# HGRN2 output norm on the transfer quads: square sums folded onto 64 partitions, high and low parts stacked in one operand, and the norm steps rescheduled

A Trainium2 kernel in raw Bass, reviewed for correctness before it was run.

## The reference

~~~python
import math
import jax, jax.numpy as jnp
from jax import lax
import numpy as np
D_MODEL = 1024
BATCH = 1
SEQ = 512
DEPTH = 2
N_MIXERS = 2
EXPAND = 2
D_INNER = EXPAND * D_MODEL
EPS = 1e-6
HG_DK = 128
HG_HEADS = D_INNER // HG_DK
HG_DV = D_INNER // HG_HEADS
HG_CHUNK = 32
ATT_HEAD_DIM = 128
ATT_HEADS = D_INNER // ATT_HEAD_DIM
DILATED_GROUPS = ((128, 1), (512, 4), (2048, 16))
N_GROUPS = len(DILATED_GROUPS)
ATT_BLOCK = 128
N_BUCKETS = 32
MAX_DISTANCE = 2048
N_A = (DEPTH + 1) // 2
N_B = DEPTH // 2
ATT_IN_COLS = (3 * N_GROUPS + 1) * D_INNER
HG_IN_COLS = 4 * D_INNER
kernel_name = "hgrn2_dilated_swa_interleaved_hybrid"
def rmsnorm(x, g):
    xf = x.astype(jnp.float32)
    y = xf * lax.rsqrt(jnp.mean(xf * xf, axis=-1, keepdims=True) + EPS)
    return (y * g.astype(jnp.float32)).astype(x.dtype)
def proj_cols(u, w, start, width):
    return u @ w[:, start:start + width]
def hgrn2_mixer(u, w_in, lb, norm_g, w_out):
    B, S, _ = u.shape
    W = D_INNER
    q = proj_cols(u, w_in, 0, W)
    f_pre = proj_cols(u, w_in, W, W)
    i_in = proj_cols(u, w_in, 2 * W, W)
    gate = proj_cols(u, w_in, 3 * W, W)
    f = lb + (1.0 - lb) * jax.nn.sigmoid(f_pre.astype(jnp.float32))
    log_f = jnp.log(f)
    k = 1.0 - f
    n_chunks = S // HG_CHUNK
    def chunks(t):
        t = t.astype(jnp.float32).reshape(B, n_chunks, HG_CHUNK, HG_HEADS, -1)
        return t.transpose(1, 0, 3, 2, 4)
    causal = jnp.tril(jnp.ones((HG_CHUNK, HG_CHUNK), dtype=bool))
    def step(state, xs):
        q_c, k_c, lf_c, v_c = xs
        b = jnp.cumsum(lf_c, axis=2)
        b_last = b[:, :, -1:, :]
        q_dec = q_c * jnp.exp(b)
        scores = jnp.einsum('bhcd,bhsd->bhcs', q_dec, k_c * jnp.exp(-b))
        scores = jnp.where(causal, scores, 0.0)
        o = (jnp.einsum('bhcs,bhse->bhce', scores, v_c)
             + jnp.einsum('bhcd,bhde->bhce', q_dec, state))
        state = (jnp.exp(b_last[:, :, 0, :])[..., None] * state
                 + jnp.einsum('bhcd,bhce->bhde', k_c * jnp.exp(b_last - b), v_c))
        return state, o
    s0 = jnp.zeros((B, HG_HEADS, HG_DK, HG_DV), jnp.float32)
    _, o = lax.scan(step, s0, (chunks(q), chunks(k), chunks(log_f), chunks(i_in)))
    o = o.transpose(1, 0, 3, 2, 4).reshape(B, S, HG_HEADS, HG_DV)
    o = o * lax.rsqrt(jnp.mean(o * o, axis=-1, keepdims=True) + EPS)
    o = o.reshape(B, S, D_INNER) * norm_g.astype(jnp.float32)
    y = o * jax.nn.silu(gate.astype(jnp.float32))
    return y.astype(u.dtype) @ w_out
def t5_bucket(dist):
    max_exact = N_BUCKETS // 2
    df = jnp.maximum(dist, 1).astype(jnp.float32)
    large = max_exact + (jnp.log(df / max_exact) / math.log(MAX_DISTANCE / max_exact)
                         * (N_BUCKETS - max_exact)).astype(jnp.int32)
    large = jnp.minimum(large, N_BUCKETS - 1)
    return jnp.where(dist < max_exact, dist, large)
def dilated_group(q, k, v, bias_table, window, dilation):
    B, S, H, E = q.shape
    d = dilation
    L = S // d
    n_blk = -(-L // ATT_BLOCK)
    Lp = n_blk * ATT_BLOCK
    sub_window = window // d
    def by_residue(t):
        t = t.reshape(B, L, d, H, E).transpose(0, 2, 1, 3, 4)
        return jnp.pad(t, ((0, 0), (0, 0), (0, Lp - L), (0, 0), (0, 0)))
    def banded(t):
        t = jnp.pad(t, ((0, 0), (0, 0), (ATT_BLOCK, 0), (0, 0), (0, 0)))
        t = t.reshape(B, d, n_blk + 1, ATT_BLOCK, H, E)
        return jnp.concatenate([t[:, :, :-1], t[:, :, 1:]], axis=3)
    qb = by_residue(q).reshape(B, d, n_blk, ATT_BLOCK, H, E)
    kb = banded(by_residue(k))
    vb = banded(by_residue(v))
    a = jnp.arange(ATT_BLOCK)[:, None]
    c = jnp.arange(2 * ATT_BLOCK)[None, :]
    rel = ATT_BLOCK + a - c
    band = (rel >= 0) & (rel <= sub_window)
    kpos = (jnp.arange(n_blk)[:, None, None] - 1) * ATT_BLOCK + c[None]
    mask = band[None] & (kpos >= 0)
    bucket = t5_bucket(jnp.maximum(rel, 0) * d)
    bias = bias_table[bucket].astype(jnp.float32).transpose(2, 0, 1)
    s = jnp.einsum('brnqhe,brnkhe->brnhqk', qb, kb,
                   preferred_element_type=jnp.float32) * (E ** -0.5) + bias
    s = jnp.where(mask[None, None, :, None], s, -1e30)
    m = jnp.max(s, axis=-1, keepdims=True)
    p = jnp.exp(s - m)
    den = jnp.sum(p, axis=-1)
    o = jnp.einsum('brnhqk,brnkhe->brnqhe', p, vb.astype(jnp.float32))
    o = o / den.transpose(0, 1, 2, 4, 3)[..., None]
    lse = (m[..., 0] + jnp.log(den)).transpose(0, 1, 2, 4, 3)
    o = o.reshape(B, d, Lp, H, E)[:, :, :L].transpose(0, 2, 1, 3, 4).reshape(B, S, H, E)
    lse = lse.reshape(B, d, Lp, H)[:, :, :L].transpose(0, 2, 1, 3).reshape(B, S, H)
    return o, lse
def dilated_attention_mixer(u, w_in, rel_bias, w_out):
    B, S, _ = u.shape
    W = D_INNER
    outs, lses = [], []
    for g, (window, dilation) in enumerate(DILATED_GROUPS):
        base = 3 * g * W
        q = proj_cols(u, w_in, base, W).reshape(B, S, ATT_HEADS, ATT_HEAD_DIM)
        k = proj_cols(u, w_in, base + W, W).reshape(B, S, ATT_HEADS, ATT_HEAD_DIM)
        v = proj_cols(u, w_in, base + 2 * W, W).reshape(B, S, ATT_HEADS, ATT_HEAD_DIM)
        table = rel_bias[:, g * ATT_HEADS:(g + 1) * ATT_HEADS]
        o, lse = dilated_group(q, k, v, table, window, dilation)
        outs.append(o)
        lses.append(lse)
    wts = jax.nn.softmax(jnp.stack(lses, axis=0), axis=0)
    o = jnp.einsum('gbsh,gbshe->bshe', wts, jnp.stack(outs, axis=0)).reshape(B, S, W)
    gate = proj_cols(u, w_in, 3 * N_GROUPS * W, W)
    y = o * jax.nn.silu(gate.astype(jnp.float32))
    return y.astype(u.dtype) @ w_out
def setup_inputs(seed: int = 0) -> dict:
    key = jax.random.key(seed)
    ks = jax.random.split(key, 10)
    f32 = jnp.float32
    x = jax.random.normal(ks[0], (BATCH, SEQ, D_MODEL), f32)
    ln_g = 1.0 + 0.02 * jax.random.normal(ks[1], (DEPTH, D_MODEL), f32)
    hg_w_in = jax.random.normal(ks[2], (N_A, D_MODEL, HG_IN_COLS), f32) * D_MODEL ** -0.5
    hg_lb_logits = 0.1 * jax.random.normal(ks[3], (DEPTH + 1, D_INNER), f32)
    hg_norm_g = 1.0 + 0.02 * jax.random.normal(ks[4], (N_A, D_INNER), f32)
    hg_w_out = jax.random.normal(ks[5], (N_A, D_INNER, D_MODEL), f32) * D_INNER ** -0.5
    att_w_in = jax.random.normal(ks[6], (N_B, D_MODEL, ATT_IN_COLS), f32) * D_MODEL ** -0.5
    att_w_out = jax.random.normal(ks[7], (N_B, D_INNER, D_MODEL), f32) * D_INNER ** -0.5
    rel_bias = 0.2 * jax.random.normal(ks[8], (N_BUCKETS, N_GROUPS * ATT_HEADS), f32)
    final_g = 1.0 + 0.02 * jax.random.normal(ks[9], (D_MODEL,), f32)
    return {"x": x, "ln_g": ln_g, "hg_w_in": hg_w_in, "hg_lb_logits": hg_lb_logits,
            "hg_norm_g": hg_norm_g, "hg_w_out": hg_w_out, "att_w_in": att_w_in,
            "att_w_out": att_w_out, "rel_bias": rel_bias, "final_g": final_g}
def reference(x, ln_g, hg_w_in, hg_lb_logits, hg_norm_g, hg_w_out, att_w_in, att_w_out,
              rel_bias, final_g):
    lower_bounds = jnp.cumsum(jax.nn.softmax(hg_lb_logits.astype(jnp.float32), axis=0), axis=0)
    h = x
    for i in range(DEPTH):
        u = rmsnorm(h, ln_g[i])
        j = i // N_MIXERS
        if i % N_MIXERS == 0:
            y = hgrn2_mixer(u, hg_w_in[j], lower_bounds[i], hg_norm_g[j], hg_w_out[j])
        else:
            y = dilated_attention_mixer(u, att_w_in[j], rel_bias, att_w_out[j])
        h = h + y.astype(h.dtype)
    return rmsnorm(h, final_g)
_drawn_inputs = setup_inputs
def setup_inputs(seed=0):
    import zlib
    import numpy as np
    out = dict(_drawn_inputs(seed))
    spreads = {}
    factors = {}
    for name, (base, spread) in spreads.items():
        noise = np.random.default_rng([zlib.crc32(name.encode()), seed]).standard_normal(out[name].shape)
        drawn = base * np.exp(spread * noise) if base else spread * noise
        out[name] = __import__('jax').numpy.asarray(drawn.astype(out[name].dtype))
    for name, factor in factors.items():
        out[name] = (out[name] * factor).astype(out[name].dtype)
    return out
~~~

## The kernel before

This version passed the check below.

Parts that the change does not touch are left out, as marked.

~~~python
import itertools
from contextlib import ExitStack
import numpy as np
import concourse.bass as bass
from concourse import mybir
F32 = mybir.dt.float32
F32R = mybir.dt.float32r
ALU = mybir.AluOpType
ACT = mybir.ActivationFunctionType
AX = mybir.AxisListType
ds = bass.ds
P = 128
S = 512
D = 1024
W = 2048
KT = D // P
H = W // P
HQ = 4
NQ = H // HQ
ST = S // P
CH = 32
NC = P // CH
GROUPS = 3
RES = 4
BUCKETS = 32
EPS = 1e-6
QSCALE = float(P) ** -0.5
MASKED = -1e30
LN_MAX = 2.0 ** 63
SLOTS = 4
TW = 1024
BANKS = 3
EXT = 384
class Layer:
    def __init__(self, tile0, event0, value0, per_head, groups):
        self.value0 = value0
        self.per_head, self.groups = per_head, groups
# ... lines 38 to 66 left out
HG = Layer(0, 0, 0, 3, 1)
AT = Layer(HG.tiles, HG.events, 3 * NQ * HG.groups, 7, GROUPS)
HG_COLS = (1 * W, 0 * W, 3 * W)
AT_COLS = (0, W, 6 * W, 7 * W, 3 * W, 4 * W, 9 * W)
HG_VALUE = (2 * W,)
AT_VALUE = (2 * W, 5 * W, 8 * W)
IN_LOOP = (2, 0, 1)
F_, Q_, G_ = 0, 1, 2
Q0, K0, Q2, K2, Q1, K1, GA = range(7)
LINKS_HG = 4 * 5
LINKS_AT = 4 * 8
CLASSES = 4
MEM = P // CLASSES
PAIR = P + MEM
STEPS = P // (CLASSES * RES)
TILES = [(0, 0)] + [(b, c) for b in range(1, ST) for c in (b - 1, b)] + [(r, g) for g in (1, 2) for r in range(RES)]
NATURAL = 2 * ST - 1
TURNED = NATURAL + RES
BATCHES = [range(i, min(i + 4, TURNED)) for i in range(0, TURNED, 4)]
def program(nc, x, ln_g, hg_w_in, hg_lb, hg_norm, hg_w_out, at_w_in, at_w_out, rel_bias, final_g,
            consts, classes, relmask, out):
    ctx = ExitStack()
    with ctx:
        def sb(name, shape, dt=F32):
            return ctx.enter_context(nc.sbuf_tensor(name, shape, dt))
        def sem(name):
            return ctx.enter_context(nc.semaphore(name))
# ... lines 94 to 97 left out
        ext_dram = nc.dram_tensor("ext_rows", [GROUPS, H, EXT], F32, kind="Internal").ap()
        bias_dram = nc.dram_tensor("bias_tiles", [H, P, 4 * P], F32, kind="Internal").ap()
        nat_dram = nc.dram_tensor("natural_stats", [2, S], F32, kind="Internal").ap()
        res_dram = nc.dram_tensor("residue_stats", [2, S], F32, kind="Internal").ap()
# ... lines 102 to 106 left out
        ones = sb("ones", [P, P])
        ones_r = sb("ones_r", [P, P], F32R)
        u = {"hi": sb("u_hi", [P, KT, S], F32R), "lo": sb("u_lo", [P, KT, S], F32R)}
        hT = sb("hT", [P, KT, S])
        raw = sb("raw", [P, SLOTS, TW])
        w = {"hi": sb("w_hi", [P, SLOTS, TW], F32R), "lo": sb("w_lo", [P, SLOTS, TW], F32R)}
        y = {"hi": sb("y_hi", [P, HQ, S], F32R), "lo": sb("y_lo", [P, HQ, S], F32R)}
        v_sb = [sb(f"v{g}", [P, ST, S]) for g in range(GROUPS)]
        y_f = sb("y_f", [P, S])
        eg = sb("eg", [P, S])
        sg = sb("sg", [P, S])
        tmp = sb("tmp", [P, 2, S])
        osq_hi, osq_lo = sb("osq_hi", [P, S], F32R), sb("osq_lo", [P, S], F32R)
        osq = {"hi": osq_hi[:, :], "lo": osq_lo[:, :]}
        rstd = sb("rstd", [P, S])
        rows = sb("rows", [P, 10, S])
        ef, fg, kk, lnf, bb, eb, enb, kend, turned_row, sT = [rows[:, i, :] for i in range(10)]
        turned_keys = turned_row[:, 0:(ST - 1) * P].rearrange("p (q b n) -> p q b n", q=NC, n=CH)
        sq_sum = rows[:, 0, :]
        qx = sb("qx", [P, ST, NC + 1, NC, CH])
        aft = sb("aft", [P, S])
        kT = sb("kT", [P, ST - 1, P])
        keys_of = lambda b: kT[:, b, :]
        state = sb("state", [P, ST - 1, P])
# ... lines 131 to 165 left out
        proj = [ctx.enter_context(nc.psum_tensor(f"proj{i}", [P, S], F32)) for i in range(BANKS)]
        inner = [ctx.enter_context(nc.psum_tensor(f"inner{i}", [P, S], F32)) for i in range(5)]
# ... lines 168 to 174 left out
        bank_free = [sem(f"bank_free{i}") for i in range(BANKS)]
        def sems(names):
            return [sem(n) for n in names.split()]
        ones_ready, ones_r_ready, eps_ready, x_T, x_copied = sems("ones_ready ones_r_ready eps_ready x_T x_copied")
# ... lines 179 to 182 left out
        sp_met, pool_met = sems("sp_met pool_met")
        hi_ready, w_ready, value_tile_done, proj_done = sems("hi_ready w_ready value_tile_done proj_done")
        raw_hi_ready, raw_ready = sems("raw_hi_ready raw_ready")
        sq_ready, sq_added, feature_sums = sems("sq_ready sq_added feature_sums")
        rcol_step, rcol_ready, rstd_step = sems("rcol_step rcol_ready rstd_step")
        rstd_ready, u_made, u_hi_ready, u_ready = sems("rstd_ready u_made u_hi_ready u_ready")
        link_hg, link_at = sems("link_hg link_at")
        sigf_bounded, sigf_step, sigf_ready = sems("sigf_bounded sigf_step sigf_ready")
        sigma_bounded, sigma_step, sigma_ready = sems("sigma_bounded sigma_step sigma_ready")
        f_ready, lnf_ready, b_ready, eb_ready = sems("f_ready lnf_ready b_ready eb_ready")
        q_ready, keys_ready, scores_done, sT_ready = sems("q_ready keys_ready scores_done sT_ready")
        kend_ready = sem("kend_ready")
        keys_turned, keys_kept, keys_low, keys_high = sems("keys_turned keys_kept keys_low keys_high")
        kT_done, kT_ready, U_done, state_ready = sems("kT_done kT_ready U_done state_ready")
        squared, osq_hi_ready, osq_ready = sems("squared osq_hi_ready osq_ready")
        osum_done, orstd_step, orstd_ready = sems("osum_done orstd_step orstd_ready")
        O_done, y_made, y_hi_ready, y_ready = sems("O_done y_made y_hi_ready y_ready")
        nat_done, res_done, nat_logits = sems("nat_done res_done nat_logits")
        res_logits, nat_probs, res_probs, bias_used = sems("res_logits nat_probs res_probs bias_used")
        stat_a, stat_b, merge_in, merge_exp = sems("stat_a stat_b merge_in merge_exp")
        scaled, T_done, T_even, T_odd = sems("scaled T_done T_even T_odd")
        spread_out = sem("spread_out")
        blocks_turned, pT_moved = sems("blocks_turned pT_moved")
        r_moved = [sem(f"r_moved{s}") for s in range(ST)]
        v_moved = [sem(f"v_moved{s}") for s in range(ST)]
        v_turned = [sem(f"v_turned{i}") for i in range(2)]
        fin_T, fin_base, fin_sq, fin_step, fin_rstd, fin_ready = sems("fin_T fin_base fin_sq fin_step fin_rstd fin_ready")
        fin_gained, fin_scaled = sems("fin_gained fin_scaled")
        bias_loaded = [sem("bias_n_loaded"), sem("bias_r_loaded")]
        out_stored = [sem(f"out_stored{i}") for i in range(2 * ST)]
        def head(q, h):
            return q * HQ + h
        def by_transfer(last):
            return not last
        def square_of(transfer):
            return tmp[:, 0, :] if transfer else enb[:, :]
        STRIPS = [(c, i) for c in range(NC) for i in range(NC) if c != i]
        BY_POOL = 6
        def move_strips(eng, strips, moved):
            for c, i in strips:
                eng.dma_start(kT[c * CH:(c + 1) * CH, :, i * CH:(i + 1) * CH],
                              turned_keys[i * CH:(i + 1) * CH, c, :, :]).then_inc(moved, 16)
        def own_keys(g):
            return g - (H - HQ) + 1
        def quads(eng, body):
            with eng.Fori(0, NQ - 1) as q:
                body(q, False)
            body(NQ - 1, True)
        def wait_turn(eng, met, signal, value):
            eng.wait_ge(signal, value)
# ... lines 233 to 268 left out
        def _(sp):
# ... lines 270 to 279 left out
            def load_after(layer, q, n, last):
                number, slot, _ = layer.tile(q, n)
# ... lines 282 to 311 left out
            with nc.allow_non_contiguous_dma("bias table with the heads on partitions"):
                sp.dma_start(relb_sb, rel_bias.rearrange("b (g h) -> h (b g)", g=GROUPS)).then_inc(const_loaded[5], 16)
            for layer in (HG, AT):
                for n in range(layer.pro):
                    load_after(layer, None, n, False)
                def body(q, last):
                    for n in range(layer.quad_tiles(last)):
                        load_after(layer, q, n, last)
                        h = (n - SLOTS) // HG.per_head
                        if layer is HG and n - SLOTS == h * HG.per_head and 0 <= h < HQ and by_transfer(last):
                            wait_turn(sp, sp_met, keys_turned, head(q, h) + 1)
                            move_strips(sp, STRIPS[BY_POOL:], keys_high)
                quads(sp, body)
            sp.wait_ge(O_done, 2 * H)
            sp.dma_start(fg_bc, final_g.rearrange("(a d) -> a d", a=1).broadcast_to([P, D])).then_inc(const_loaded[0], 16)
            own = [i for i in range(2 * ST) if i != 2 * ST - 2]
            for n, i in enumerate(own):
                sp.wait_ge(fin_ready, n + 1)
                sp.dma_start(out_v[i // 2, :, (i % 2) * S:(i % 2 + 1) * S], nat[i // 2][:, i % 2, :])\
# ... lines 331 to 335 left out
        def _(pool):
# ... lines 337 to 352 left out
            def add_bias(some):
                for g, bucket, first, count in some:
                    run = slice(g * EXT + first, g * EXT + first + count)
                    ins = nc.gpsimd.tensor_scalar(ext_sb[:, run], ext_sb[:, run],
                                                  relb_sb[:, bucket * GROUPS + g:bucket * GROUPS + g + 1], None, ALU.add)
                return ins
            add_bias(runs[:len(runs) // 2])
            turn_chunks(None)
            def move_keys(q, h):
                wait_turn(pool, pool_met, keys_turned, head(q, h) + 1)
                move_strips(pool, STRIPS[:BY_POOL], keys_low)
            def hg_body(q, last):
                for h in range(HQ):
                    if by_transfer(last):
                        move_keys(q, h)
                if not last:
                    turn_chunks(q)
            quads(pool, hg_body)
            add_bias(runs[len(runs) // 2:]).then_inc(ext_ready, 1)
            pool.wait_ge(ext_ready, 1)
            pool.dma_start(ext_dram.rearrange("g h e -> h g e"),
                           ext_sb.rearrange("h (g e) -> h g e", g=GROUPS)).then_inc(ext_stored, 16)
            pool.wait_ge(ext_stored, 16)
            pool.dma_start(bias_dram[:, :, 0:2 * P], bass.AP(ext_dram.tensor, P - 1, [[EXT, H], [-1, P], [1, 2 * P]]))\
                .then_inc(bias_stored, 16)
            for c in range(CLASSES):
                own = slice(c * MEM, (c + 1) * MEM)
                pool.dma_start(bias_dram[:, own, 2 * P:3 * P],
                               bass.AP(ext_dram.tensor, H * EXT + 2 * P - 1 - c, [[EXT, H], [-CLASSES, MEM], [1, P]]))\
# ... lines 382 to 411 left out
            def body(q, last):
# ... lines 413 to 419 left out
                if not last:
                    move_blocks(q, HQ - 1)
                    wait_turn(pool, pool_met, O_done, H + head(q, HQ - 1) + 1)
                    move_classes(q, range(2))
                    move_residues(q)
# ... lines 425 to 427 left out
        def _(pe):
# ... lines 429 to 434 left out
            def head_tile(layer, q, n, half, first=False):
                number, slot, _ = layer.tile(q, n)
# ... lines 437 to 447 left out
            def values(layer, q, group, s, half):
# ... lines 449 to 453 left out
                for i in range(2 * half, 2 * half + 2):
                    number, slot, _ = layer.tile(q, first + i)
# ... lines 456 to 467 left out
            def value_step(layer, group, k, s):
                number, slot, _ = layer.tile(None, 4 * group + k // 2)
# ... lines 470 to 491 left out
            def feature_sum():
                pe.wait_ge(sq_added, KT - 1)
                nc.tensor.matmul(p_ss[:, :], ones[:, :], sq_sum[:, :], start=True, stop=True).then_inc(feature_sums, 1)
            def out_column(layer, q, tile, event, c, heads):
                number, slot, _ = layer.tile(q, tile)
# ... lines 497 to 499 left out
                for k in heads:
                    if c == 0:
                        pe.wait_ge(y_ready, (0 if layer is HG else H) + head(q, k) + 1)
                    at = (2 * k + c % 2) * P
                    ins = split_matmuls(proj[bank], lambda a: w[a][:, slot, at:at + P],
# ... lines 505 to 514 left out
            def last_head_rows(t, half):
                h = HQ - 1
                first = AT.heads + 2 * half
                slot = AT.tile(NQ - 1, first)[1]
                if t == 0:
                    pe.wait_ge(w_ready, AT.tile(NQ - 1, first + 1)[0] + 1)
# ... lines 521 to 569 left out
            pe.wait_ge(const_loaded[3], 16)
            nc.tensor.transpose(p_ss[:, 64:80], prow[0:16, P:2 * P], ident[0:16, 0:16]).then_inc(gain_T, 1)
            idle_products(8)
            x_transposes(0, 1)
# ... lines 574 to 589 left out
            pe.wait_ge(diag_ready, 1)
            nc.tensor.matmul(p_ss[:, :], ones[:, :], y_f[:, :], start=True, stop=True).then_inc(rstd_spread, 1)
            for k in (3, 4):
                for s in range(ST):
# ... lines 594 to 596 left out
            pe.wait_ge(x_copied, 2 * ST)
            nc.tensor.transpose(inner[1][:, 0:64], prow[0:64, 0:P], ident[0:64, 0:64]).then_inc(param_T, 1)
            for k in (5, 6, 7):
                for s in range(ST):
                    value_step(HG, 0, k, s)
            pe.wait_ge(ones_r_ready, 1)
            def strip(b, c):
                p = NC - 1 - c if b % 2 else c
                return slice(p * CH, (p + 1) * CH)
            def scores(g, transfer):
                pe.wait_ge(keys_ready, g + 1)
                for b in range(ST):
# ... lines 609 to 622 left out
                ins.then_inc(kT_done, 1)
            def updates(g, h, transfer):
                if h == 0:
                    for turned in v_turned:
# ... lines 627 to 637 left out
            def outputs(g, h):
                pe.wait_ge(q_ready, g + 1)
                pe.wait_ge(sT_ready, g + 1)
                pe.wait_ge(state_ready, g + 1)
                for b in range(ST):
                    s = slice(b * P, (b + 1) * P)
                    ins = nc.tensor.matmul(p_O[:, s], v_sb[0][:, b, h * P:(h + 1) * P], sT[:, s],
                                           start=True, stop=(b == 0))
                    if b:
                        ins = nc.tensor.matmul(p_O[:, s].rearrange("p (j c) -> p j c", c=CH), state[:, b - 1, :],
                                               q_steps(b, 1, 0, NC), start=False, stop=True)
                ins.then_inc(O_done, 1)
            def norm_sum(g):
                pe.wait_ge(osq_ready, g + 1)
                nc.tensor.matmul(p_ss[:, :], ones_r[:, :], osq["hi"], start=True, stop=False)
                nc.tensor.matmul(p_ss[:, :], ones_r[:, :], osq["lo"], start=False, stop=True).then_inc(osum_done, 1)
            def recurrence(g, h, half, transfer):
                late = 1 if transfer else 0
                if half == 0:
                    scores(g, transfer)
                elif half == 1 + late:
                    updates(g, h, transfer)
                elif half == 2 + late:
                    outputs(g, h)
                elif half == 3 + late:
                    norm_sum(g)
            def hg_body(q, last):
                for h in range(HQ):
                    for half in range(2 * HG.per_head):
                        head_tile(HG, q, HG.per_head * h + half // 2, half % 2, first=(h == 0 and half < 2))
                        if h:
                            recurrence(head(q, h - 1), h - 1, half, by_transfer(last))
                for half in range(KT):
                    if last:
                        out_column(HG, q, HG.heads + half // 2, HG.heads + half, half, range(HQ - 1))
                    else:
                        values(HG, q, 0, half // 2, half % 2)
                    recurrence(head(q, HQ - 1), HQ - 1, half, by_transfer(last))
                out_projection(HG, q, last)
            quads(pe, hg_body)
            for k in range(KT):
                if k == KT - 1:
                    feature_sum()
                for s in range(ST):
                    if k or s >= 2:
                        value_step(AT, 0, k, s)
            for k in range(KT):
# ... lines 685 to 764 left out
            def at_body(q, last):
# ... lines 766 to 775 left out
                for half in range(KT if last else 2 * AT.pro):
# ... lines 777 to 779 left out
                    else:
                        if half == 2 * (2 * ST - 1):
                            pe.wait_ge(res_logits, head(q, HQ - 1) + 1)
                        values(AT, q, half // 8, half // 2 % 4, half % 2)
                        attention(head(q, HQ - 1), q, HQ - 1, half - 1, last)
# ... lines 785 to 787 left out
        def _(act):
            def split_hi(layer, q, n, last):
                number, slot, use = layer.tile(q, n)
# ... lines 791 to 793 left out
                wait_tile_done(act, layer, q, n, last)
                nc.scalar.activation(w["hi"][:, slot, :], raw[:, slot, :], ACT.Copy).then_inc(hi_ready, 1)
            def copy_values(layer, q, group, e):
                _, bank, _ = layer.event(q, e)
# ... lines 798 to 824 left out
            def u_high(which, k):
                wait_tile_done(act, AT if which else HG, None, 4 * which + k // 2, False)
                act.wait_ge(u_made, which * KT + k + 1)
                nc.scalar.activation(u["hi"][:, k, :], tmp[:, k % 2, :], ACT.Copy).then_inc(u_hi_ready, 1)
            def raw_high(k):
                wait_emptied(act, HG, NQ - 1, HG.heads + KT + k)
                nc.scalar.activation(u["hi"][:, k, :], hT[:, k, :], ACT.Copy, scale=param[:, 64 + KT + k:65 + KT + k])\
                    .then_inc(raw_hi_ready, 1)
            def square_column(k):
                if k >= 3:
                    act.wait_ge(sq_added, k - 2)
                nc.scalar.activation(tmp[:, k % 2, :] if k else sq_sum[:, :], hT[:, k, :], ACT.Square).then_inc(sq_ready, 1)
            def first_hi(k):
                half = slice((k % 2) * S, (k % 2 + 1) * S)
# ... lines 839 to 852 left out
            def x_square(t):
                act.wait_ge(x_loaded[t], 16)
                if t > 1:
                    act.wait_ge(x_squared, t - 1)
                nc.scalar.activation(spare[t], nat[t], ACT.Square, accum_out=cols[:, t:t + 1]).then_inc(x_squared, 1)
            x_square(0)
            x_high(0)
# ... lines 860 to 880 left out
            act.wait_ge(rstd_spread, 1)
            nc.scalar.activation(rstd[:, :], p_ss[:, :], ACT.Copy).then_inc(rstd_ready, 1)
            first_hi(6)
            first_hi(7)
# ... lines 885 to 919 left out
            act.wait_ge(ones_ready, 1)
            nc.scalar.activation(ones_r[:, :], ones[:, :], ACT.Copy).then_inc(ones_r_ready, 1)
            raw_value_events_hg()
            act.wait_ge(lb_step, 3)
            nc.scalar.activation(param[:, 0:3 * H], param[:, 0:3 * H], ACT.Exp).then_inc(lb_exp, 1)
            def kT_copy(g):
                act.wait_ge(kT_done, own_keys(g))
                nc.scalar.activation(kT[:, :, :].rearrange("p a b -> p (a b)"), p_kT[:, 0:(ST - 1) * P], ACT.Copy)\
                    .then_inc(kT_ready, 1)
            def keep_keys(g):
                act.wait_ge(keys_turned, g + 1)
                for c in range(NC):
                    own = slice(c * CH, (c + 1) * CH)
                    ins = nc.scalar.activation(kT[own, :, own], turned_keys[own, c, :, :], ACT.Copy)
                ins.then_inc(keys_kept, 1)
            def square(g, transfer):
                act.wait_ge(O_done, g + 1)
                nc.scalar.activation(square_of(transfer), p_O[:, :], ACT.Square).then_inc(squared, 1)
                act.wait_ge(squared, g + 1)
                nc.scalar.activation(osq["hi"], square_of(transfer), ACT.Copy).then_inc(osq_hi_ready, 1)
            def out_rstd(g):
                act.wait_ge(osum_done, g + 1)
                nc.scalar.activation(rstd[:, :], p_ss[:, :], ACT.Ln, scale=1.0 / P, bias=eps[:, :]).then_inc(orstd_step, 1)
                act.wait_ge(orstd_step, g + 1)
                nc.scalar.activation(rstd[:, :], rstd[:, :], ACT.Exp, scale=-0.5).then_inc(orstd_ready, 1)
            def y_high(g, slot):
                act.wait_ge(y_made, g + 1)
                nc.scalar.activation(y["hi"][:, slot, :], y_f[:, :], ACT.Copy).then_inc(y_hi_ready, 1)
            def sigmoid(g):
                act.wait_ge(sigma_bounded, g + 1)
                nc.scalar.activation(eg[:, :], eg[:, :], ACT.Ln, bias=ones[:, 0:1]).then_inc(sigma_step, 1)
                act.wait_ge(sigma_step, 2 * g + 2)
                nc.scalar.activation(eg[:, :], eg[:, :], ACT.Exp, scale=-1.0).then_inc(sigma_ready, 1)
            def hg_body(q, last):
                for h in range(HQ):
                    g, before = head(q, h), head(q, h - 1) if h else None
                    late, soon = h and by_transfer(last), h and not by_transfer(last)
                    number, bank, _ = HG.event(q, 3 * h + F_)
                    if soon:
                        kT_copy(before)
                    act.wait_ge(proj_done, number + 1)
                    nc.scalar.activation(ef[:, :], proj[bank][:, :], ACT.Exp, scale=-1.0).then_inc(bank_free[bank], 1)
                    act.wait_ge(sigf_bounded, g + 1)
                    nc.scalar.activation(ef[:, :], ef[:, :], ACT.Ln, bias=ones[:, 0:1]).then_inc(sigf_step, 1)
                    act.wait_ge(sigf_step, g + 1)
                    nc.scalar.activation(ef[:, :], ef[:, :], ACT.Exp, scale=-1.0).then_inc(sigf_ready, 1)
                    split_hi(HG, q, 3 * h + F_, last)
                    act.wait_ge(f_ready, g + 1)
                    nc.scalar.activation(lnf[:, :], fg[:, :], ACT.Ln).then_inc(lnf_ready, 1)
                    if soon:
                        square(before, False)
                    act.wait_ge(b_ready, g + 1)
                    nc.scalar.activation(eb[:, :], bb[:, :], ACT.Exp).then_inc(eb_ready, 1)
                    if soon:
                        out_rstd(before)
                    nc.scalar.activation(enb[:, :], bb[:, :], ACT.Exp, scale=-1.0).then_inc(eb_ready, 1)
                    if late:
                        square(before, True)
                    split_hi(HG, q, 3 * h + Q_, last)
                    if late:
                        out_rstd(before)
                    if soon:
                        y_high(before, h - 1)
                    number, bank, _ = HG.event(q, 3 * h + G_)
                    act.wait_ge(proj_done, number + 1)
                    nc.scalar.activation(eg[:, :], proj[bank][:, :], ACT.Exp, scale=-1.0).then_inc(sigma_step, 1)
                    split_hi(HG, q, 3 * h + G_, last)
                    if by_transfer(last):
                        keep_keys(g)
                    if late and h < HQ - 1:
                        y_high(before, h - 1)
                    if h == HQ - 1 and not by_transfer(last):
                        kT_copy(g)
                    sigmoid(g)
                    if late and h == HQ - 1:
                        y_high(before, h - 1)
                g = head(q, HQ - 1)
                square(g, by_transfer(last))
                if not last:
                    copy_values(HG, q, 0, HG.heads)
                    copy_values(HG, q, 0, HG.heads + 1)
                out_rstd(g)
                y_high(g, HQ - 1)
                if not last:
                    value_events(HG, q, 0, 2)
                for i in range(4):
                    if last:
# ... lines 1007 to 1016 left out
            act.wait_ge(feature_sums, 1)
            nc.scalar.activation(rstd[:, :], p_ss[:, :], ACT.Ln, scale=1.0 / D, bias=eps[:, :]).then_inc(rstd_step, 1)
            act.wait_ge(rstd_step, 1)
            nc.scalar.activation(rstd[:, :], rstd[:, :], ACT.Exp, scale=-0.5).then_inc(rstd_ready, 1)
# ... lines 1021 to 1034 left out
            def store_natural(g):
                act.wait_ge(nat_probs, 4 * g + 4)
                act.dma_start(natural[0], stat[:, 0, :, :].rearrange("p k b -> p (k b)"),
                              allow_slow_non_contiguous=True).then_inc(stat_a, 16)
            def load_natural(g):
                act.wait_ge(stat_a, 48 * g + 16)
# ... lines 1041 to 1046 left out
            def load_residue(g):
                act.wait_ge(stat_b, 48 * g + 32)
                act.dma_start(stat_o[:, 0, :, :].rearrange("p k b -> p (k b)"), natural[1],
                              allow_slow_non_contiguous=True).then_inc(stat_b, 16)
            def merge_exps(g):
                act.wait_ge(merge_in, g + 1)
                nc.scalar.activation(merge[:, :, :, :], both[:, :, :, :], ACT.Exp).then_inc(merge_exp, 1)
            def copy_odd():
                act.wait_ge(T_done, 2)
                nc.scalar.activation(pT[:, BATCHES[1][0]:BATCHES[1][-1] + 1, :],
                                     p_T[1][:, :].rearrange("p (a b) -> p a b", b=P), ACT.Copy).then_inc(T_odd, 1)
            def at_body(q, last):
                for h in range(HQ):
# ... lines 1060 to 1135 left out
            act.wait_ge(fin_rstd, ST)
            nc.scalar.activation(nat[ST - 1][:, 0, :], y_f[:, :], ACT.Copy, scale=cols[:, 12 + ST - 1:12 + ST]).then_inc(fin_scaled, 1)
            act.wait_ge(fin_scaled, 1)
            act.dma_start(out_v[ST - 1, :, 0:S], nat[ST - 1][:, 0, :]).then_inc(out_stored[2 * ST - 2], 16)
        @block.vector
        def _(dve):
            def split_lo(layer, q, n, last):
                if layer is AT and last and n + SLOTS >= layer.quad_tiles(True):
                    return
                number, slot, _ = layer.tile(q, n)
                dve.wait_ge(hi_ready, number + SLOTS + 1)
                nc.vector.tensor_tensor(w["lo"][:, slot, :], raw[:, slot, :], w["hi"][:, slot, :].bitcast(F32),
                                        ALU.subtract).then_inc(w_ready, 1)
            def first_lo(k):
                half = slice((k % 2) * S, (k % 2 + 1) * S)
# ... lines 1151 to 1155 left out
            def norm(which):
                dve.wait_ge(rstd_ready, which + 1)
                for k in range(KT + 1):
# ... lines 1159 to 1164 left out
                    if k:
                        dve.wait_ge(u_hi_ready, which * KT + k)
                        nc.vector.tensor_tensor(u["lo"][:, k - 1, :], tmp[:, (k - 1) % 2, :],
                                                u["hi"][:, k - 1, :].bitcast(F32), ALU.subtract).then_inc(u_ready, 1)
                    if which and k and k % 2 == 0:
                        split_lo(AT, None, 4 + k // 2 - 1, False)
# ... lines 1171 to 1181 left out
            def add_squares(k):
                dve.wait_ge(sq_ready, k + 1)
                if k > 1:
                    dve.wait_ge(sq_added, k - 1)
                nc.vector.tensor_tensor(sq_sum[:, :], sq_sum[:, :], tmp[:, k % 2, :], ALU.add).then_inc(sq_added, 1)
            nc.vector.memset(eps[:, :], EPS).then_inc(eps_ready, 1)
            def block(t, n):
                half, tile = n // ST, n % ST
                return t[:, 4 * half:4 * half + 4, tile * P:(tile + 1) * P]
            def x_low(n):
                dve.wait_ge(raw_hi_ready, n + 1)
                nc.vector.tensor_tensor(block(u["lo"], n), inner[1 + n % 3][:, :].rearrange("p (a b) -> p a b", b=P),
                                        block(u["hi"], n).bitcast(F32), ALU.subtract).then_inc(raw_ready, 1)
            def x_copy(n):
                nc.vector.tensor_copy(block(hT, n), inner[1 + n % 3][:, :].rearrange("p (a b) -> p a b", b=P))\
                    .then_inc(x_copied, 1)
            dve.wait_ge(gain_T, 1)
            nc.vector.tensor_copy(param[:, 64:80], p_ss[:, 64:80]).then_inc(gain_ready, 1)
            dve.wait_ge(gain_ready, 1)
            x_low(0)
# ... lines 1202 to 1299 left out
            def decays(link, q, h, g, low_before, transfer):
                number, bank, _ = HG.event(q, 3 * h + Q_)
                chunk = lambda t: t[:, :].rearrange("p (b j c) -> p b j c", b=ST, j=NC)
                A = chunk(eb)[:, :, :, CH - 1:CH]
# ... lines 1304 to 1323 left out
                nc.vector.tensor_tensor(tail[:, :, 0:1], tail[:, :, 1:2], A[:, :, 0, :], ALU.mult)
                nc.vector.tensor_tensor(chunk(kend), chunk(aft),
                                        tail[:, :, 1:NC + 1].unsqueeze(3).broadcast_to([P, ST, NC, CH]), ALU.mult)\
                    .then_inc(kend_ready, 1)
                if transfer:
                    turn_keys(g)
                nc.vector.tensor_tensor(qstep(4), qx[:, :, 3, 3:NC, :],
                                        A[:, :, 0:NC - 3, :].broadcast_to([P, ST, NC - 3, CH]), ALU.mult)\
                    .then_inc(q_ready, 1)
            def osq_low(g, transfer):
                dve.wait_ge(osq_hi_ready, g + 1)
                nc.vector.tensor_tensor(osq["lo"], square_of(transfer), osq["hi"].bitcast(F32), ALU.subtract).then_inc(osq_ready, 1)
            def hg_output(link, g):
                dve.wait_ge(orstd_ready, g + 1)
                link(nc.vector.tensor_tensor(y_f[:, :], p_O[:, :], rstd[:, :], ALU.mult))
                nc.vector.scalar_tensor_tensor(out=y_f[:, :], in0=y_f[:, :], scalar=param[:, ds(g + 3 * H, 1)],
                                               in1=sg[:, :], op0=ALU.mult, op1=ALU.mult).then_inc(y_made, 1)
            def y_low(g, slot):
                dve.wait_ge(y_hi_ready, g + 1)
                nc.vector.tensor_tensor(y["lo"][:, slot, :], y_f[:, :], y["hi"][:, slot, :].bitcast(F32), ALU.subtract)\
                    .then_inc(y_ready, 1)
            def add_out(layer, q, event, k):
                number, bank, _ = layer.event(q, event)
                dve.wait_ge(proj_done, number + 1)
                nc.vector.tensor_tensor(hT[:, k, :], hT[:, k, :], proj[bank][:, :], ALU.add)\
                    .then_inc(bank_free[bank], 1)
            def out_shares(layer, q, last):
# ... lines 1351 to 1385 left out
            def hg_body(q, last):
                links = 0
                def link(ins):
                    nonlocal links
                    links += 1
                    ins.then_inc(link_hg, 1)
                    dve.wait_ge(link_hg, q * LINKS_HG + links)
                for h in range(HQ):
                    g, before = head(q, h), head(q, h - 1) if h else None
                    late, soon = h and by_transfer(last), h and not by_transfer(last)
                    if h:
                        gate(HG, q, h - 1, before, 3 * (h - 1) + G_)
                        mask_scores(before)
                    wait_emptied(dve, HG, q, 3 * h + F_)
                    bound(ef, sigf_bounded)
                    if h:
                        states(link, before)
                    forget(g)
                    cumulate(g)
                    split_lo(HG, q, 3 * h + F_, last)
                    if h:
                        osq_low(before, late)
                    if soon:
                        hg_output(link, before)
                    decays(link, q, h, g, soon and h == HQ - 1, by_transfer(last))
                    split_lo(HG, q, 3 * h + Q_, last)
                    if late and h < HQ - 1:
                        hg_output(link, before)
                    if soon and h < HQ - 1:
                        y_low(before, h - 1)
                    bound_gate(g)
                    split_lo(HG, q, 3 * h + G_, last)
                    if late and h == HQ - 1:
                        hg_output(link, before)
                    if late:
                        y_low(before, h - 1)
                g = head(q, HQ - 1)
                gate(HG, q, HQ - 1, g, 3 * (HQ - 1) + G_)
                if last:
                    add_out(HG, q, HG.heads, 0)
                mask_scores(g)
                states(link, g)
                if last:
                    add_out(HG, q, HG.heads + 1, 1)
                    add_out(HG, q, HG.heads + 2, 2)
                osq_low(g, by_transfer(last))
                if last:
                    add_out(HG, q, HG.heads + 3, 3)
                hg_output(link, g)
                y_low(g, HQ - 1)
                if last:
                    for k in range(4, KT):
                        add_out(HG, q, HG.heads + k, k)
                else:
                    for n in range(4):
# ... lines 1441 to 1453 left out
            dve.wait_ge(rcol_step, 1)
            nc.vector.tensor_reduce(cols[:, 8:8 + ST], picked, AX.X, ALU.add).then_inc(rcol_ready, 1)
            split_lo(AT, None, 3, False)
            norm(1)
# ... lines 1458 to 1520 left out
            def at_output(g):
                dve.wait_ge(O_done, H + g + 1)
                nc.vector.tensor_tensor(y_f[:, :], p_O[:, :], sg[:, :], ALU.mult).then_inc(y_made, 1)
            def at_body(q, last):
                links = 0
# ... lines 1526 to 1640 left out
def kernel(**inputs):
# ... lines 1642 to 1652 left out
    args = [nc.dram_tensor(n, v.shape, F32, kind="ExternalInput").ap() for n, v in arrays.items()]
    out = nc.dram_tensor("out", (S, D), F32, kind="ExternalOutput").ap()
# ... lines 1655 to 1658 left out
~~~

## The change

On the quads that move their keys by DMA, the sum of squares behind the output norm is to cost one matmul instead of two. ScalarE squares the two partition halves of `p_O` into the lower 64 partitions, VectorE adds them, and the float32r high part and its remainder are stacked in the two halves of `osq_hi`, so one product with `ones_r` sums everything. The norm matmul and the rstd step move later in the PE and ScalarE streams to cover the extra handoff. `by_transfer` gains a head argument, so the choice can later be made per head.

~~~diff
--- before.py
+++ after.py
@@ -117,8 +117,9 @@
         sg = sb("sg", [P, S])
         tmp = sb("tmp", [P, 2, S])
         osq_hi, osq_lo = sb("osq_hi", [P, S], F32R), sb("osq_lo", [P, S], F32R)
         osq = {"hi": osq_hi[:, :], "lo": osq_lo[:, :]}
+        low_half, high_half = slice(0, P // 2), slice(P // 2, P)
         rstd = sb("rstd", [P, S])
         rows = sb("rows", [P, 10, S])
         ef, fg, kk, lnf, bb, eb, enb, kend, turned_row, sT = [rows[:, i, :] for i in range(10)]
         turned_keys = turned_row[:, 0:(ST - 1) * P].rearrange("p (q b n) -> p q b n", q=NC, n=CH)
@@ -193,9 +194,9 @@
         q_ready, keys_ready, scores_done, sT_ready = sems("q_ready keys_ready scores_done sT_ready")
         kend_ready = sem("kend_ready")
         keys_turned, keys_kept, keys_low, keys_high = sems("keys_turned keys_kept keys_low keys_high")
         kT_done, kT_ready, U_done, state_ready = sems("kT_done kT_ready U_done state_ready")
-        squared, osq_hi_ready, osq_ready = sems("squared osq_hi_ready osq_ready")
+        squared, halves_added, osq_hi_ready, osq_ready = sems("squared halves_added osq_hi_ready osq_ready")
         osum_done, orstd_step, orstd_ready = sems("osum_done orstd_step orstd_ready")
         O_done, y_made, y_hi_ready, y_ready = sems("O_done y_made y_hi_ready y_ready")
         nat_done, res_done, nat_logits = sems("nat_done res_done nat_logits")
         res_logits, nat_probs, res_probs, bias_used = sems("res_logits nat_probs res_probs bias_used")
@@ -211,12 +212,10 @@
         bias_loaded = [sem("bias_n_loaded"), sem("bias_r_loaded")]
         out_stored = [sem(f"out_stored{i}") for i in range(2 * ST)]
         def head(q, h):
             return q * HQ + h
-        def by_transfer(last):
+        def by_transfer(last, h):
             return not last
-        def square_of(transfer):
-            return tmp[:, 0, :] if transfer else enb[:, :]
         STRIPS = [(c, i) for c in range(NC) for i in range(NC) if c != i]
         BY_POOL = 6
         def move_strips(eng, strips, moved):
             for c, i in strips:
@@ -317,9 +316,9 @@
                 def body(q, last):
                     for n in range(layer.quad_tiles(last)):
                         load_after(layer, q, n, last)
                         h = (n - SLOTS) // HG.per_head
-                        if layer is HG and n - SLOTS == h * HG.per_head and 0 <= h < HQ and by_transfer(last):
+                        if layer is HG and n - SLOTS == h * HG.per_head and 0 <= h < HQ and by_transfer(last, h):
                             wait_turn(sp, sp_met, keys_turned, head(q, h) + 1)
                             move_strips(sp, STRIPS[BY_POOL:], keys_high)
                 quads(sp, body)
             sp.wait_ge(O_done, 2 * H)
@@ -362,9 +361,9 @@
                 wait_turn(pool, pool_met, keys_turned, head(q, h) + 1)
                 move_strips(pool, STRIPS[:BY_POOL], keys_low)
             def hg_body(q, last):
                 for h in range(HQ):
-                    if by_transfer(last):
+                    if by_transfer(last, h):
                         move_keys(q, h)
                 if not last:
                     turn_chunks(q)
             quads(pool, hg_body)
@@ -646,34 +645,38 @@
                     if b:
                         ins = nc.tensor.matmul(p_O[:, s].rearrange("p (j c) -> p j c", c=CH), state[:, b - 1, :],
                                                q_steps(b, 1, 0, NC), start=False, stop=True)
                 ins.then_inc(O_done, 1)
-            def norm_sum(g):
+            def norm_sum(g, transfer):
                 pe.wait_ge(osq_ready, g + 1)
+                if transfer:
+                    nc.tensor.matmul(p_ss[:, :], ones_r[:, :], osq["hi"], start=True, stop=True).then_inc(osum_done, 1)
+                    return
                 nc.tensor.matmul(p_ss[:, :], ones_r[:, :], osq["hi"], start=True, stop=False)
                 nc.tensor.matmul(p_ss[:, :], ones_r[:, :], osq["lo"], start=False, stop=True).then_inc(osum_done, 1)
-            def recurrence(g, h, half, transfer):
+            def recurrence(g, h, half, last):
+                transfer = by_transfer(last, h)
                 late = 1 if transfer else 0
                 if half == 0:
                     scores(g, transfer)
                 elif half == 1 + late:
                     updates(g, h, transfer)
                 elif half == 2 + late:
                     outputs(g, h)
-                elif half == 3 + late:
-                    norm_sum(g)
+                elif half == 3 + 2 * late:
+                    norm_sum(g, transfer)
             def hg_body(q, last):
                 for h in range(HQ):
                     for half in range(2 * HG.per_head):
                         head_tile(HG, q, HG.per_head * h + half // 2, half % 2, first=(h == 0 and half < 2))
                         if h:
-                            recurrence(head(q, h - 1), h - 1, half, by_transfer(last))
+                            recurrence(head(q, h - 1), h - 1, half, last)
                 for half in range(KT):
                     if last:
                         out_column(HG, q, HG.heads + half // 2, HG.heads + half, half, range(HQ - 1))
                     else:
                         values(HG, q, 0, half // 2, half % 2)
-                    recurrence(head(q, HQ - 1), HQ - 1, half, by_transfer(last))
+                    recurrence(head(q, HQ - 1), HQ - 1, half, last)
                 out_projection(HG, q, last)
             quads(pe, hg_body)
             for k in range(KT):
                 if k == KT - 1:
@@ -933,11 +936,17 @@
                     ins = nc.scalar.activation(kT[own, :, own], turned_keys[own, c, :, :], ACT.Copy)
                 ins.then_inc(keys_kept, 1)
             def square(g, transfer):
                 act.wait_ge(O_done, g + 1)
-                nc.scalar.activation(square_of(transfer), p_O[:, :], ACT.Square).then_inc(squared, 1)
+                if transfer:
+                    nc.scalar.activation(tmp[low_half, 0, :], p_O[low_half, :], ACT.Square)
+                    nc.scalar.activation(tmp[low_half, 1, :], p_O[high_half, :], ACT.Square).then_inc(squared, 1)
+                    act.wait_ge(halves_added, g + 1)
+                    nc.scalar.activation(osq_hi[low_half, :], tmp[low_half, 0, :], ACT.Copy).then_inc(osq_hi_ready, 1)
+                    return
+                nc.scalar.activation(enb[:, :], p_O[:, :], ACT.Square).then_inc(squared, 1)
                 act.wait_ge(squared, g + 1)
-                nc.scalar.activation(osq["hi"], square_of(transfer), ACT.Copy).then_inc(osq_hi_ready, 1)
+                nc.scalar.activation(osq["hi"], enb[:, :], ACT.Copy).then_inc(osq_hi_ready, 1)
             def out_rstd(g):
                 act.wait_ge(osum_done, g + 1)
                 nc.scalar.activation(rstd[:, :], p_ss[:, :], ACT.Ln, scale=1.0 / P, bias=eps[:, :]).then_inc(orstd_step, 1)
                 act.wait_ge(orstd_step, g + 1)
@@ -952,9 +961,9 @@
                 nc.scalar.activation(eg[:, :], eg[:, :], ACT.Exp, scale=-1.0).then_inc(sigma_ready, 1)
             def hg_body(q, last):
                 for h in range(HQ):
                     g, before = head(q, h), head(q, h - 1) if h else None
-                    late, soon = h and by_transfer(last), h and not by_transfer(last)
+                    late, soon = h and by_transfer(last, h - 1), h and not by_transfer(last, h - 1)
                     number, bank, _ = HG.event(q, 3 * h + F_)
                     if soon:
                         kT_copy(before)
                     act.wait_ge(proj_done, number + 1)
@@ -975,27 +984,27 @@
                     nc.scalar.activation(enb[:, :], bb[:, :], ACT.Exp, scale=-1.0).then_inc(eb_ready, 1)
                     if late:
                         square(before, True)
                     split_hi(HG, q, 3 * h + Q_, last)
-                    if late:
-                        out_rstd(before)
                     if soon:
                         y_high(before, h - 1)
                     number, bank, _ = HG.event(q, 3 * h + G_)
                     act.wait_ge(proj_done, number + 1)
                     nc.scalar.activation(eg[:, :], proj[bank][:, :], ACT.Exp, scale=-1.0).then_inc(sigma_step, 1)
+                    if late:
+                        out_rstd(before)
                     split_hi(HG, q, 3 * h + G_, last)
-                    if by_transfer(last):
+                    if by_transfer(last, h):
                         keep_keys(g)
                     if late and h < HQ - 1:
                         y_high(before, h - 1)
-                    if h == HQ - 1 and not by_transfer(last):
+                    if h == HQ - 1 and not by_transfer(last, h):
                         kT_copy(g)
                     sigmoid(g)
                     if late and h == HQ - 1:
                         y_high(before, h - 1)
                 g = head(q, HQ - 1)
-                square(g, by_transfer(last))
+                square(g, by_transfer(last, HQ - 1))
                 if not last:
                     copy_values(HG, q, 0, HG.heads)
                     copy_values(HG, q, 0, HG.heads + 1)
                 out_rstd(g)
@@ -1329,11 +1338,19 @@
                     turn_keys(g)
                 nc.vector.tensor_tensor(qstep(4), qx[:, :, 3, 3:NC, :],
                                         A[:, :, 0:NC - 3, :].broadcast_to([P, ST, NC - 3, CH]), ALU.mult)\
                     .then_inc(q_ready, 1)
+            def add_halves(g):
+                dve.wait_ge(squared, g + 1)
+                nc.vector.tensor_tensor(tmp[low_half, 0, :], tmp[low_half, 0, :], tmp[low_half, 1, :], ALU.add)\
+                    .then_inc(halves_added, 1)
             def osq_low(g, transfer):
                 dve.wait_ge(osq_hi_ready, g + 1)
-                nc.vector.tensor_tensor(osq["lo"], square_of(transfer), osq["hi"].bitcast(F32), ALU.subtract).then_inc(osq_ready, 1)
+                if transfer:
+                    nc.vector.tensor_tensor(osq_hi[high_half, :], tmp[low_half, 0, :], osq_hi[low_half, :].bitcast(F32),
+                                            ALU.subtract).then_inc(osq_ready, 1)
+                    return
+                nc.vector.tensor_tensor(osq["lo"], enb[:, :], osq["hi"].bitcast(F32), ALU.subtract).then_inc(osq_ready, 1)
             def hg_output(link, g):
                 dve.wait_ge(orstd_ready, g + 1)
                 link(nc.vector.tensor_tensor(y_f[:, :], p_O[:, :], rstd[:, :], ALU.mult))
                 nc.vector.scalar_tensor_tensor(out=y_f[:, :], in0=y_f[:, :], scalar=param[:, ds(g + 3 * H, 1)],
@@ -1391,9 +1408,9 @@
                     ins.then_inc(link_hg, 1)
                     dve.wait_ge(link_hg, q * LINKS_HG + links)
                 for h in range(HQ):
                     g, before = head(q, h), head(q, h - 1) if h else None
-                    late, soon = h and by_transfer(last), h and not by_transfer(last)
+                    late, soon = h and by_transfer(last, h - 1), h and not by_transfer(last, h - 1)
                     if h:
                         gate(HG, q, h - 1, before, 3 * (h - 1) + G_)
                         mask_scores(before)
                     wait_emptied(dve, HG, q, 3 * h + F_)
@@ -1402,13 +1419,15 @@
                         states(link, before)
                     forget(g)
                     cumulate(g)
                     split_lo(HG, q, 3 * h + F_, last)
+                    if late:
+                        add_halves(before)
                     if h:
                         osq_low(before, late)
                     if soon:
                         hg_output(link, before)
-                    decays(link, q, h, g, soon and h == HQ - 1, by_transfer(last))
+                    decays(link, q, h, g, soon and h == HQ - 1, by_transfer(last, h))
                     split_lo(HG, q, 3 * h + Q_, last)
                     if late and h < HQ - 1:
                         hg_output(link, before)
                     if soon and h < HQ - 1:
@@ -1427,9 +1446,11 @@
                 states(link, g)
                 if last:
                     add_out(HG, q, HG.heads + 1, 1)
                     add_out(HG, q, HG.heads + 2, 2)
-                osq_low(g, by_transfer(last))
+                if by_transfer(last, HQ - 1):
+                    add_halves(g)
+                osq_low(g, by_transfer(last, HQ - 1))
                 if last:
                     add_out(HG, q, HG.heads + 3, 3)
                 hg_output(link, g)
                 y_low(g, HQ - 1)
~~~

## The check

The check is the build for the chip, then a run in the instruction-level simulator with its race detector on. The run must end, and the outputs must be finite and agree with the reference within bounds. The ways it can end:

A. it passes
B. a data race: two accesses to the same memory (SBUF, PSUM or DRAM) that nothing orders, a PSUM bank conflict among them
C. a semaphore race: a wait that different increments can meet, or an increment or clear that is not ordered with a wait and can change what the wait sees
D. deadlock or hang: instructions wait on each other for ever, whether the build finds the cycle, the simulator stops, or the run times out
E. NaN or inf turns up in an output or on the way
F. wrong values: finite, but they differ from the reference by more than the check allows
G. a read of memory that was never written or still holds another tile's data, or an access out of bounds
H. the build refuses the kernel: no space, an operand or instruction that the hardware rules do not allow, or a check of the builder such as low-precision accumulation
I. the chip stops the program with an error

## The review, before the run

**Handoff per head (transfer quads).** ACT waits for `O_done` and writes `tmp[low_half, 0, :]` and `tmp[low_half, 1, :]`. Only the second square increments `squared`. ACT completes in order, and `keep_keys` already signals four copies with one increment. DVE waits `squared >= g+1`, adds in place and increments `halves_added`. ACT waits for that and writes `osq_hi[low_half]`. DVE waits `osq_hi_ready` and writes `osq_hi[high_half]`, and PE waits `osq_ready`. DVE's read of its own sum is ordered by the round trip through ACT. PE sees ACT's half through DVE's wait.

**Counts.** `add_halves` runs for `before` at h = 1, 2, 3 and once in the tail: four per quad, twelve over q = 0..2. ACT waits for g+1 with g = 0..11, contiguous from zero. The last quad touches neither side of `halves_added`. `squared`, `osq_hi_ready`, `osq_ready` and `osum_done` still get one increment per head. `add_halves` adds no `link`, so `LINKS_HG` holds.

**Reuse.**
- `tmp[low, 0]`: the next square follows `out_rstd(g)`, whose `osum_done` wait follows `osq_low(g)` through PE. Safe.
- `tmp[low, 1]`: read only by `add_halves`. ACT passes `halves_added` before any later write, including the later `square_column`. Safe.
- `osq_hi`: ACT rewrites it only after `osum_done` of the previous head. The full-width write at g = 12 follows `out_rstd(11)`. Safe.
- `p_ss`: `norm_sum(g+1)` needs `osq_ready`, which follows ACT's Ln of head g. Safe.
- `p_O`: the next `outputs` waits for `state_ready`, which DVE gives after the previous `hg_output`. Safe.
- `eg`: its Exp now precedes `out_rstd(before)`, but ACT has already passed `b_ready` and `halves_added`, both after DVE's `gate(before)`. Safe.

**Deadlock.** This needs the most tracing, because ACT now blocks inside `square`. In head h, DVE reaches `add_halves` after `split_lo(F_)`, whose `hi_ready` ACT gave before the square. `O_done` comes from PE at half 3, after `sT_ready` and `state_ready`, both earlier on DVE.

`norm_sum` moves to `3 + 2 * late` = 5, inside the six halves of a head. It follows the G product, so ACT's order (wait G `proj_done`, Exp, then `osum_done`) agrees with PE's. The G tile was split four tiles earlier, and `gate(before)` releases its bank at the start of DVE's trip.

DVE's `hg_output` waits for `orstd_ready` before `bound_gate`. ACT needs `sigma_bounded` only in `sigmoid`, after `out_rstd`. At h = 3, `split_lo(G_)` needs `split_hi(G_)`, which needs `norm_sum(2)`, which needs only the earlier `osq_low`.

In the tail, the third value product needs the G bank, which `gate` frees before `add_halves`. The fourth needs `copy_values(HG.heads)`, which does not wait for the norm. No cycle found.

**Operands.** Both DVE inputs start at partition 0 and only the output starts at 64. The Trainium skill's VectorE page ties its hang to two SBUF inputs in different quadrants, which this is not. The ACT square reads PSUM from partition 64 and writes SBUF from 0, each through dim 0 of its own access pattern. Both writers of `osq_hi` output float32r.

**Numerics.** The sum over 128 rows of the stacked operand is sum(hi) + sum(lo) over 64 folded rows, equal to the old total up to rounding. All 128 rows are written before the first read. `scale=1.0 / P` remains right.

**Renames.** Every visible `by_transfer` call has two arguments and every visible `square_of` is gone. `recurrence` gets h-1 for the previous head, and `late` and `soon` use h-1.

**Least trust.** The partition-shifted ACT and DVE forms, which no visible line used before, and uses of `tmp[:, 1, :]` or stale calls in omitted lines. The omitted code cannot be closed entirely, but the `halves_added` wait orders later ACT writes there.

A 82%, B 5%, C 1%, D 4%, E 1%, F 3%, G 1%, H 3%, I 0%.

Forecast: A.

## The result

The version passed the check. It also gave the right result on a Trainium2 chip.

## Why

The version ended, agreed with the reference, and raised no race, so the orderings below are consistent with the run. No trial with a part removed is shown. The slips named here come from reading the code and were not run.

**The new round trip between ScalarE and VectorE.** Each transfer head passes through ACT, DVE, ACT, DVE, PE. ACT signals `squared` on the second square only, which covers both because ACT runs its queue in order. DVE adds after `dve.wait_ge(squared, g + 1)`. ACT copies after `act.wait_ge(halves_added, g + 1)`. DVE subtracts after `dve.wait_ge(osq_hi_ready, g + 1)`, and that wait also orders DVE behind its own sum. Had ACT kept the old `act.wait_ge(squared, g + 1)`, its copy would have raced with the add.

**Counts.** `add_halves` runs at h = 1, 2, 3 and once after the loop. With NQ = 4, three quads use the transfer path, which gives twelve increments. ACT waits for 1 to 12 in order. The last quad neither raises `halves_added` nor waits on it, so no value is skipped.

**The moved norm product.** A head has six halves, 0 to 5, and `half == 3 + 2 * late` gives 5 on the transfer path. That is the last half that exists for heads whose recurrence runs inside the next head. One more step would have given 6. The product for those heads would never have been issued, and ACT would have waited on `osum_done` for ever.

**No cycle at the G tile.** On PE, `head_tile` at half 5 comes before `recurrence` at half 5. On ACT, the wait for the G product and its Exp come before `out_rstd(before)`. Both engines therefore take the two events in the same order. On DVE, `gate(before)` opens the trip and `add_halves(before)` and `osq_low(before, late)` come after `split_lo(HG, q, 3 * h + F_, last)`. `hg_output` comes later still, so DVE has supplied the norm's inputs before it waits on `orstd_ready`.

**Reuse of the operand.** ACT rewrites `osq_hi[low_half, :]` for the next head only after `out_rstd` has waited on `osum_done`. DVE rewrites the upper half only after ACT's `osq_hi_ready`. The first full-width write in the last quad follows the last transfer head's `out_rstd` in the same way.

**Earlier readers of `tmp`.** The second square newly writes `tmp[low_half, 1, :]`. ACT does so after `O_done`, PE raises that after waiting on `state_ready`, and DVE appears to raise `state_ready` in `states(link, before)`, whose body is left out. If so, any DVE read of `tmp` placed earlier in its stream is finished before the write.

**The sum itself.** Row p of the low half holds the high part of row p plus row p + 64. Row p + 64 holds its remainder. A product of all 128 rows with `ones_r` gives the old total up to rounding, so `scale=1.0 / P` stays right. Leaving out the remainder would have dropped the correction that the second product used to add.

**Not settled.** The run does not show whether the change saves time. It also does not separate these orderings from others in the omitted lines. The new argument of `by_transfer` changes no result yet, because the body is still `return not last`.

## On a chip

A simulator pass leaves open how silicon treats the newly shifted forms, an ACT square from PSUM partition 64 into SBUF partition 0 and a DVE subtract from partition 0 into 64. Overlaps on a PSUM bank, which the Trainium skill's page "PSUM — Partial Sum Buffer" says the hardware reports as an error without arbitrating, fall under the check's outcome B, and none was raised. The stated Trainium2 run also gave the right result, so the shifted forms worked in that run. The only DVE hang tied to partitions in the skill's VectorE page needs two SBUF inputs in different quadrants, and the code gives both inputs partition 0.

## The review in hindsight

The forecast was right. The steps that decided it were the count, "four per quad, twelve over q = 0..2", and the trace under **Deadlock**, which set ACT's new wait inside `square` against PE's half 5 and DVE's order of `gate`, `add_halves` and `hg_output`. Those are the places where an added wait and a moved product could most easily have broken the kernel.

There is one real gap. For `tmp[low, 1]` the review shows that later writes wait for the add, and it leaves earlier readers of `tmp[:, 1, :]` to the "Least trust" line. Its phrase "read only by `add_halves`" is also too wide, since the visible `add_squares`, `norm` and `u_high` read both halves of `tmp` elsewhere in the kernel. Part of the gap could be closed without listing the omitted readers. The second square waits for `O_done`, `outputs` waits for `state_ready`, and DVE, if the omitted body of `states` raises `state_ready` as its name and place suggest, does so after everything earlier in its stream. That would cover earlier DVE readers wherever they stand.

## What to carry to other kernels

When a handoff gains another round trip between two engines, place the new wait in each engine's stream and check that both meet the shared events in the same order. When a step is moved by changing its index, check that the index still occurs in the loop, since a step that never runs leaves its waiter hanging. When a scratch buffer is used more widely, check earlier readers as well as later writers. When operands move to other partitions, check that two SBUF inputs of one VectorE instruction start in the same quadrant.
